# A change to a kernel

A Trainium2 kernel in raw Bass. Each change is traced through the code before it is run; then its result is given, and at the end why.

## The inputs

From the reference program:

~~~python
D_MODEL = 1024
BATCH = 1
SEQ = 256
DEPTH = 2
CHUNK = 64
Q_BLOCK = 128
RMS_EPS = 1e-6
FOX_HEADS = 4
FOX_HEAD_DIM = 64
DSA_HEADS = 4
DSA_HEAD_DIM = 64
DSA_KV_RANK = 128
IDX_HEADS = 8
IDX_HEAD_DIM = 32
IDX_TOPK = 256
RWKV_HEADS = 8
RWKV_HEAD_DIM = 64
RWKV_W_LORA = 64
RWKV_A_LORA = 64
RWKV_V_LORA = 32
RWKV_G_LORA = 128
RWKV_LN_EPS = 64e-5
FOX_W = FOX_HEADS * FOX_HEAD_DIM
DSA_W = DSA_HEADS * DSA_HEAD_DIM
RWKV_W = RWKV_HEADS * RWKV_HEAD_DIM
N_BRANCH = 3
GATE_W = N_BRANCH * D_MODEL
D_FF_DENSE = 2816
N_EXPERTS = 8
TOP_K_EXPERTS = 2
D_FF_EXPERT = 3584
FOX_COLS = (FOX_W, FOX_W, FOX_W, FOX_HEADS)
DSA_COLS = (DSA_W, DSA_KV_RANK, IDX_HEADS * IDX_HEAD_DIM, IDX_HEAD_DIM, IDX_HEADS)
RWKV_COLS = (RWKV_W, RWKV_W, RWKV_W, RWKV_W_LORA, RWKV_A_LORA, RWKV_G_LORA)
FOX_IN = sum(FOX_COLS)
DSA_IN = sum(DSA_COLS)
RWKV_IN = sum(RWKV_COLS)
D_IN = FOX_IN + DSA_IN + RWKV_IN + GATE_W
kernel_name = "hybrid_fox_dsa_rwkv7_moe_trunk"
~~~

The reference program's inputs, by name, type and shape:

~~~text
x: float32 [1, 256, 1024]
w_in: float32 [2, 1024, 6316]
b_gate: float32 [2, 3072]
g_mix: float32 [2, 1024]
fox_f_bias: float32 [2, 4]
dsa_kv_norm: float32 [2, 128]
dsa_w_uk: float32 [2, 4, 64, 128]
dsa_w_uv: float32 [2, 4, 128, 64]
rwkv_mu: float32 [2, 1792]
rwkv_w0: float32 [2, 512]
rwkv_w_up: float32 [2, 64, 512]
rwkv_a0: float32 [2, 512]
rwkv_a_up: float32 [2, 64, 512]
rwkv_g_up: float32 [2, 128, 512]
rwkv_k_k: float32 [2, 512]
rwkv_k_a: float32 [2, 512]
rwkv_r_k: float32 [2, 8, 64]
rwkv_ln_g: float32 [2, 512]
rwkv_ln_b: float32 [2, 512]
vres_down: float32 [1, 1024, 32]
vres_mu: float32 [1, 32]
vres_up: float32 [1, 32, 512]
vres_v0: float32 [1, 512]
p_fox: float32 [2, 256, 1024]
p_dsa: float32 [2, 256, 1024]
p_rwkv: float32 [2, 512, 1024]
w_out: float32 [2, 1024, 1024]
g_ffn: float32 [2, 1024]
ffn_w_gate: float32 [1, 1024, 2816]
ffn_w_up: float32 [1, 1024, 2816]
ffn_w_down: float32 [1, 2816, 1024]
router_w: float32 [1, 1024, 8]
router_b: float32 [1, 8]
moe_w_gate: float32 [1, 8, 1024, 3584]
moe_w_up: float32 [1, 8, 1024, 3584]
moe_w_down: float32 [1, 8, 3584, 1024]
g_final: float32 [1024]
~~~

## The kernel

This version passes the check below. Parts that the changes do not touch are left out, as marked.

~~~python
from contextlib import ExitStack
import concourse.bass as bass
from concourse import mybir
F32 = mybir.dt.float32
I32 = mybir.dt.int32
ALU = mybir.AluOpType
ACT = mybir.ActivationFunctionType
AX = mybir.AxisListType.X
P = 128
D = 1024
KD = D // P
T = 256
NT = T // P
DEPTH = 2
CHUNK = 64
EPS = 1e-6
FH, DH, RH, IH = 4, 4, 8, 8
HD = 64
TOPK = min(256, T // 4)
W_FOX = FH * HD
W_DSA = DH * HD
W_RW = RH * HD
KV = 128
# ... lines 24 to 27 left out
FF = 2816
NE = 8
FFE = 3584
NITEM = 16
LN_EPS = 64e-5
DECAY = 0.6065306597126334
NEG = -1e30
SLOT = KD * 512
CAP = 96
NG = CAP // 32
HALVES = ((0, 512), (2048, 384))
NLOAD = 24
def trunk(nc, a, out):
    ctx = ExitStack()
    with ctx:
# ... lines 43 to 45 left out
        def place(name, shape, at=None, dt=F32):
            n = 4
            for s in shape[1:]:
                n *= s
            if at is None:
                at = cursor[0]
                cursor[0] = (at + n + 31) // 32 * 32
            assert at + n <= end, (name, at + n, end)
            return nc.alloc_sbuf_tensor_at(name, shape, dt, offset=at)
        def overlay(at, limit, items):
            made = {}
            for name, shape in items:
                n = 4
                for s in shape[1:]:
                    n *= s
                made[name] = place(name, shape, at)
                at += (n + 31) // 32 * 32
                assert at <= limit, (name, at, limit)
            return made
        ident = place("ident", [P, P])
# ... lines 66 to 74 left out
        cst = place("cst", [P, 8])
        rs = place("rs", [P, T])
        VA = place("VA", [P, P])
        VB = place("VB", [P, 64])
        fbias = place("fbias", [4, DEPTH])
        vlmu = place("vlmu", [32, 1])
        vl = place("vl", [32, T])
        lora0 = cursor[0]
        w_lora = place("w_lora", [P, DEPTH, W_RW])
# ... lines 84 to 86 left out
        w_uk = place("w_uk", [P, DEPTH, 2, KV])
# ... lines 88 to 96 left out
        NS, NSE = 3, 8
        slots = [place(f"slot{i}", [P, SLOT], ring0 + i * SLOT * 4) for i in range(NSE)]
        moe0 = ring0 + NSE * SLOT * 4
        r1 = ring0 + NS * SLOT * 4
        L1 = [("raw", [P, 15, T + 1]), ("sg", [P, 4, T]), ("cum", [P, 4, 2, P + 1]),
              ("ep", [P, 4, 2, P + 1]), ("em", [P, 4, 2, P])]
        n1 = 32768
# ... lines 104 to 113 left out
        mx, aa, kk, kp, bb = (R2[n] for n in ("mx", "aa", "kk", "kp", "bb"))
# ... lines 115 to 117 left out
        r3 = r2 + n2
# ... lines 119 to 129 left out
                                   ("rel", [P, 2, 512]), ("dq", [P, 2, T])])
        L0, L1b, PT0, PT1, fq, fk, fv, ql, ol, rel, dq = (A3[n] for n in (
            "L0", "L1", "PT0", "PT1", "fq", "fk", "fv", "ql", "ol", "rel", "dq"))
        A1 = overlay(r1 + 15424, r1 + n1, [("fz", [4, T]), ("ft", [4, T]), ("F8", [4, T]),
                                           ("nF8", [4, T]), ("cc", [P, T]), ("ccs", [P, T]),
                                           ("cn", [P, T]), ("ct", [P, NT, P]), ("iq", [P, 2, T]),
                                           ("ik", [P, T]), ("iw", [P, NT, IH]), ("rels", [P, 2, T])])
        fz, ft, F8, nF8, cc, ccs, cn, ct, iq, ik, iw, rels = (A1[n] for n in (
            "fz", "ft", "F8", "nF8", "cc", "ccs", "cn", "ct", "iq", "ik", "iw", "rels"))
        A2 = overlay(r2 + 14336, r2 + n2, [("sc", [P, NT, T]), ("wk", [P, NT, T]), ("eq", [P, NT, T]),
                                           ("cs", [P, NT, T]), ("m8", [P, NT, 8]), ("cnt", [P, NT]),
                                           ("st", [P, 4, 4, 4]),
                                           ("crin", [P, T]), ("wrep", [P, KD, P])])
        sc, wk, eq, cs, m8, cnt, st, crin, wrep = (A2[n] for n in (
            "sc", "wk", "eq", "cs", "m8", "cnt", "st", "crin", "wrep"))
        r4 = r3 + n3
        R4 = overlay(r4, end, [("vf", [P, 4, T]), ("oF", [P, 2, T]), ("oD", [P, 2, T])])
# ... lines 147 to 156 left out
        E = overlay(moe0, end, [("ht", [P, NT, D]), ("xg", [P, KD, CAP]), ("Ys", [P, NG, 256]),
# ... lines 158 to 169 left out
        F = overlay(lora0, lora1, [("gs", [P, NG, 512]), ("av", [P, NG, 512])])
        gs, av = F["gs"], F["av"]
        aT = place("aT", [P, NG, 4, P], sq0)
        banks = [ctx.enter_context(nc.psum_tensor(f"bank{i}", [P, 512], F32)) for i in range(8)]
        def sem(name):
            return ctx.enter_context(nc.semaphore(name))
        S = {n: sem(n) for n in (
# ... lines 177 to 181 left out
            "rel_used", "hid_sig", "hid_ready", "gates_in", "hT_done", "route", "route_e", "route_x",
            "route_g", "route_n", "route_c", "route_t", "sel_item",
            "out_tok", "stored", "vector_step", "scalar_step", "pool_step",
            "tab_ready", "y_item", "yscat", "down_done", "fin_ready", "x_final", "pa_half", "ik_w",
            "slots_used", "gate_full", "gs_done", "up_full", "av_done", "t_full", "aT_done", "d_full",
            "ys_act", "ys_dve", "xg_full", "xg_done", "spt_full", "spt_done", "s_full", "x_done")}
        slot_full = [sem(f"slot_full{i}") for i in range(NSE)]
        bank_full = [sem(f"bank_full{i}") for i in range(8)]
        bank_done = [sem(f"bank_done{i}") for i in range(8)]
        def need(eng, name, value):
            assert value > 0
            eng.wait_ge(S[name], value)
        def stepper(eng, name):
            n = [0]
            def step(ins):
                ins.then_inc(S[name], 1)
                n[0] += 1
            def sync():
                if n[0]:
                    eng.wait_ge(S[name], n[0])
            return step, sync
# ... lines 203 to 205 left out
        def open_bank(pe, name):
            b = turn[0] % 8
            turn[0] += 1
            if fills[b]:
                pe.wait_ge(bank_done[b], fills[b])
            fills[b] += 1
            filling[name] = (b, fills[b])
            return banks[b]
        def close_bank(ins, name):
            ins.then_inc(bank_full[filling[name][0]], 1)
        def take(eng, name):
            b, n = filling[name]
            eng.wait_ge(bank_full[b], n)
            return banks[b]
        def done(ins, name):
            ins.then_inc(bank_done[filling[name][0]], 1)
        def need_sb(eng, name):
            b, n = filling[name]
            eng.wait_ge(bank_done[b], n)
        sturn = [0]
        loads = [0] * NSE
        load_at = {}
        def open_slot(pe, name):
            s = sturn[0] % NS
            sturn[0] += 1
            loads[s] += 1
            load_at[name] = (s, loads[s])
            pe.wait_ge(slot_full[s], 16 * loads[s])
            return slots[s]
        released = {}
        def free_slot(name, bank_name):
            b, n = filling[bank_name]
            released[name] = (bank_full[b], n)
        w_in = a["w_in"]
        def c3(t, k, n):
            return t[:, 0:k * n].rearrange("p (k n) -> p k n", k=k)
        def v2(bank):
            return bank[:, :].rearrange("p (m t) -> p m t", m=2)
        def v4(bank):
            return bank[:, :].rearrange("p (m t) -> p m t", m=4)
        block = ctx.enter_context(nc.Block())
        DOWN0 = FF // 512 + 1
        GI = 2
        DI = FF // 512
        loop_fill = {}
        @block.tensor
        def _(pe):
# ... lines 253 to 264 left out
                        k = 4 * g + j
                        ins = nc.tensor.transpose(b[:, j, :], xt[:, tt, k * P:(k + 1) * P], ident[:, :])
                    close_bank(ins, n)
            need(pe, "smallw_in", 16 * 12)
            def norm(n):
                b = open_bank(pe, f"ss{n}")
                need(pe, "sq_ready", n + 1)
                for k in range(KD):
                    ins = mm(b[:, 0:T], ones[:, :], sq[:, k, :], start=k == 0, stop=k == KD - 1)
                close_bank(ins, f"ss{n}")
                need(pe, "h_ready", KD * (n + 1))
            def unit(o, w, c, n, rhs=h, nk=KD):
                for k in range(nk):
                    ins = mm(o, w[:, k, c:c + n], rhs[:, k, :], start=k == 0, stop=k == nk - 1)
                return ins
            def pair(name, w, c, wide=P):
                b = v2(open_bank(pe, name))
                unit(b[:, 0, :], w, c, P)
                ins = unit(b[:, 1, :], w, c + P, P)
                close_bank(ins, name)
                return ins
            def tokens(o, w, c, n):
                for tt in range(NT):
                    for k in range(KD):
                        ins = mm(o[:, tt, 0:n], h[:, k, tt * P:(tt + 1) * P], w[:, k, c:c + n],
                                 start=k == 0, stop=k == KD - 1)
                return ins
            def probs_t(nm):
                need(pe, "p_ready", 2 * (2 * l + (nm == "d")) + 1)
                n = f"{l}{nm}t0"
# ... lines 295 to 305 left out
            for l in range(DEPTH):
                L = f"{l}"
# ... lines 308 to 313 left out
                b = v2(open_bank(pe, L + "fv"))
                close_bank(tokens(b, w, 0, 256), L + "fv")
                b = open_bank(pe, L + "ff")
                ins = unit(b[0:4, 0:T], w, 256, 4)
                close_bank(ins, L + "ff")
                b = v2(open_bank(pe, L + "cc"))
                wn = c3(open_slot(pe, L + "w2"), KD, 384)
# ... lines 321 to 336 left out
                need_sb(pe, L + "iq")
                need_sb(pe, L + "ik")
                for qt in range(NT):
                    nk = P * (qt + 1)
                    for r in range(4):
                        n = f"{l}rel{qt}{r}"
                        b = open_bank(pe, n)
                        o = 32 * r
                        for j in range(2):
                            ins = mm(b[:, j * nk:(j + 1) * nk], iq[o:o + 32, j, qt * P:(qt + 1) * P],
                                     ik[o:o + 32, 0:nk], start=True, stop=True)
                        close_bank(ins, n)
                b = open_bank(pe, L + "css")
                need(pe, "css", l + 1)
                close_bank(mm(b[:, 0:T], ones[:, :], ccs[:, :], start=True, stop=True), L + "css")
                need_sb(pe, L + "dq")
                for j in range(2):
                    b = v2(open_bank(pe, f"{l}ql{j}"))
                    for g in range(2):
                        ins = mm(b[:, g, :], w_uk[64 * j:64 * j + 64, l, g, :], dq[64 * j:64 * j + 64, g, :],
                                 start=True, stop=True)
                    close_bank(ins, f"{l}ql{j}")
                w = c3(open_slot(pe, L + "w4"), KD, 512)
                pair(L + "r0", w, 0)
                pair(L + "r1", w, 256)
                free_slot(L + "w4", L + "r1")
                need_sb(pe, L + "fq")
                need_sb(pe, L + "fk")
                need(pe, "fox_F", l + 1)
                def fox_scores(o, hh, qt, nk):
                    p0 = 64 * (hh % 2)
                    one_h = ident[0:4, hh:hh + 1]
                    mm(o, fq[p0:p0 + 64, hh // 2, qt * P:(qt + 1) * P], fk[p0:p0 + 64, hh // 2, 0:nk],
                       start=True, stop=False)
                    mm(o, F8[:, qt * P:(qt + 1) * P], one_h.broadcast_to([4, nk]), start=False, stop=False)
                    return mm(o, one_h.broadcast_to([4, P]), nF8[:, 0:nk], start=False, stop=True)
                for qt in range(NT):
                    for odd in range(2):
                        n = f"{l}fl{2 * qt + odd}"
                        b = v2(open_bank(pe, n))
                        for j in range(2):
                            ins = fox_scores(b[:, j, 0:P * (qt + 1)], 2 * j + odd, qt, P * (qt + 1))
                        close_bank(ins, n)
                w = c3(open_slot(pe, L + "w5"), KD, 512)
                pair(L + "k0", w, 0)
                pair(L + "k1", w, 256)
# ... lines 383 to 386 left out
                need_sb(pe, L + "fv")
                for i in range(3):
                    need_sb(pe, f"{l}ft{i}")
                b = v2(open_bank(pe, L + "fo"))
                for hh in range(4):
                    p0 = 64 * (hh % 2)
                    o = b[p0:p0 + 64, hh // 2, :]
                    mm(o, fv[:, 0, hh * 64:hh * 64 + 64], PT0[:, hh, :], start=True, stop=False)
                    ins = mm(o[:, P:T], fv[:, 1, hh * 64:hh * 64 + 64], PT1[:, hh, :], start=False, stop=True)
                close_bank(ins, L + "fo")
                pair(L + "v1", w, 256)
                free_slot(L + "w6", L + "v1")
# ... lines 399 to 436 left out
                close_bank(ins, L + "do")
                need(pe, "tanh_ready", 2 * l + 1)
                for g in range(2):
                    b = v2(open_bank(pe, f"{l}zw{g}"))
                    for j in range(2):
                        c = (2 * g + j) * P
                        ins = mm(b[:, j, :], w_lora[0:64, l, c:c + P], mx[0:64, 12, :], start=True, stop=True)
                    close_bank(ins, f"{l}zw{g}")
                for g in range(2):
                    b = v2(open_bank(pe, f"{l}za{g}"))
                    for j in range(2):
                        c = (2 * g + j) * P
                        ins = mm(b[:, j, :], w_lora[64:128, l, c:c + P], mx[64:128, 12, :], start=True, stop=True)
                    close_bank(ins, f"{l}za{g}")
                need(pe, "tanh_ready", 2 * l + 2)
                for g in range(2):
                    b = v2(open_bank(pe, f"{l}zg{g}"))
# ... lines 454 to 587 left out
                with pe.Fori(0, GI) as i:
                    for s in range(3):
                        si = (sturn[0] + s) % NS
                        pe.wait_ge(slot_full[si], i * 16 + 16 * (loads[si] + 1))
                        w = c3(slots[si], KD, 512)
                        for g in range(2):
# ... lines 594 to 711 left out
            for bi in range(8):
                pe.wait_ge(bank_done[bi], fills[bi])
            pe.wait_ge(S["tab_ready"], 2)
            items = pe.value_load(tab[0:1, NITEM:NITEM + 1], min_val=1, max_val=NITEM - 1)
            def gather():
                for half in range(2):
                    b = banks[half]
                    for j in range(4):
                        m = 4 * half + j
                        for tt in range(NT):
                            ins = mm(b[:, j * CAP:(j + 1) * CAP], ht[:, tt, m * P:(m + 1) * P], Sl[:, tt, :],
                                     start=tt == 0, stop=tt == NT - 1)
                    ins.then_inc(S["xg_full"], 1)
            pe.wait_ge(S["sel_item"], 1)
            gather()
            with pe.Fori(0, items) as i:
                def slot(n):
                    si, r = n % NSE, n // NSE
                    pe.wait_ge(slot_full[si], i * 48 + 16 * (loads[si] + r + 1))
                    return slots[si]
                def project(full, n0, width, b0, free):
# ... lines 733 to 745 left out
                def turned(half):
                    nb_ = HALVES[half][1] // P
                    for g in range(NG):
                        pe.wait_ge(S["av_done"], i * 6 + (3 + 3 * half + g + 1))
                        for b in range(nb_):
                            ins = nc.tensor.transpose(banks[3 + g][:, b * P:(b + 1) * P], av[:, g, b * P:(b + 1) * P],
                                                      ident[:, :])
                        ins.then_inc(S["t_full"], 1)
# ... lines 754 to 769 left out
                def gate_bank(g):
                    if g == 0:
                        pe.wait_ge(S["xg_done"], i * 2 + 2)
                    elif g == 2:
                        pe.wait_ge(S["x_done"], i * 4 + 1)
                def up_bank(g):
                    pe.wait_ge(S["x_done"], i * 4 + (g + 2))
                def gate_bank_again(g):
                    pe.wait_ge(S["gs_done"], i * 6 + (g + 1))
# ... lines 779 to 810 left out
            for k in range(KD):
                ins = mm(banks[7][:, 0:T], ones[:, :], sq[:, k, :], start=k == 0, stop=k == KD - 1)
            ins.then_inc(S["y_item"], 1)
            need(pe, "h_ready", KD * (n + 1))
            for tt in range(NT):
                for g in range(2):
                    b = v4(banks[2 * tt + g])
                    for j in range(4):
                        k = 4 * g + j
                        ins = nc.tensor.transpose(b[:, j, :], h[:, k, tt * P:(tt + 1) * P], ident[:, :])
                    ins.then_inc(S["yscat"], 1)
        @block.sync
        def _(sp):
            def vec(tile, row, ap):
                n = ap.shape[0]
                sp.dma_start(rows[row:row + n, tile, :], ap).then_inc(S["rows_in"], 16)
            def lk(ap):
                return ap.rearrange("l (k p) -> (l k) p", p=P)
# ... lines 829 to 844 left out
            def load(name, width, views):
                s, n = load_at[name]
                if (s, n - 1) in before:
                    sm, v = before[(s, n - 1)]
                    sp.wait_ge(sm, v)
                for i, (dst, src) in enumerate(views(slots[s])):
                    assert i == 0
                    sp.dma_start(dst, src).then_inc(slot_full[s], 16)
            before = {load_at[n]: released[n] for n in released}
            def columns(l, c0, n):
                src = w_in[l].rearrange("(k p) n -> p k n", p=P)[:, :, c0:c0 + n]
                return lambda t: [(c3(t, KD, n), src)]
            small = [
                (fbias[:, :], a["fox_f_bias"].rearrange("l h -> h l")),
                (vlmu[:, :], a["vres_mu"].rearrange("o c -> c o")),
                (w_lora[0:64, :, :], a["rwkv_w_up"].rearrange("l r c -> r l c")),
                (w_lora[64:128, :, :], a["rwkv_a_up"].rearrange("l r c -> r l c")),
# ... lines 862 to 870 left out
            for l in range(DEPTH):
                L = f"{l}"
                load(L + "w0", 512, columns(l, FOX0, 512))
                load(L + "w1", 260, columns(l, FOX0 + 512, 260))
                load(L + "w2", 384, columns(l, DSA0, 384))
                if l == 0:
                    for dst, src in small:
                        sp.dma_start(dst, src, allow_slow_non_contiguous=True).then_inc(S["smallw_in"], 16)
                load(L + "w3", 296, columns(l, DSA0 + 384, 296))
                load(L + "w4", 512, columns(l, RW0, 512))
# ... lines 881 to 889 left out
                with sp.Fori(0, GI) as i:
                    for s in range(3):
                        si = (st0 + s) % NS
                        src = wv[:, :, bass.ds(i * 1536 + (GATE0 + 512 * s), 512)]
                        bi = 2 * s + 1
                        sp.wait_ge(bank_full[bi], i + fl[bi])
                        sp.dma_start(c3(slots[si], KD, 512), src).then_inc(slot_full[si], 16)
                for s in range(3):
                    si = (st0 + s) % NS
                    before[(si, ld[si] + GI)] = (bank_full[2 * s + 1], fl[2 * s + 1] + GI)
                def branch(parts):
                    def views(t):
                        return parts(t)
                    return views
# ... lines 904 to 906 left out
                w = c3(slots[s], 4, D)
                sp.dma_start(w[:, 0:2, :], a["p_fox"][l].rearrange("(k p) n -> p k n", p=P)).then_inc(S["pa_half"], 16)
                sp.dma_start(w[:, 2:4, :], a["p_dsa"][l].rearrange("(k p) n -> p k n", p=P)).then_inc(slot_full[s], 16)
                load(L + "pb", 512, lambda t: [(c3(t, 4, D), a["p_rwkv"][l].rearrange("(k p) n -> p k n", p=P))])
                for s in range(2):
                    src = a["w_out"][l].rearrange("(k p) n -> p k n", p=P)[:, :, 512 * s:512 * s + 512]
                    load(f"{l}wo{s}", 512, lambda t: [(c3(t, KD, 512), src)])
                if l == 0:
# ... lines 915 to 922 left out
                    with sp.Fori(0, DI) as i:
                        srcs = [wg[:, :, bass.ds(i * 512, 512)], wu[:, :, bass.ds(i * 512, 512)],
                                wd[:, bass.ds(i * 4, 4), :]]
                        sp.wait_ge(bank_full[1], fl[1] + i)
                        sp.dma_start(c3(slots[sl3[0]], KD, 512), srcs[0]).then_inc(slot_full[sl3[0]], 16)
                        sp.wait_ge(bank_full[3], fl[3] + i)
                        sp.dma_start(c3(slots[sl3[1]], KD, 512), srcs[1]).then_inc(slot_full[sl3[1]], 16)
                        sp.wait_ge(S["down_done"], i)
                        sp.dma_start(c3(slots[sl3[2]], 4, D), srcs[2]).then_inc(slot_full[sl3[2]], 16)
                    c0 = DI * 512
                    sp.wait_ge(bank_full[1], fl[1] + DI)
                    sp.dma_start(c3(slots[sl3[0]], KD, 256), wg[:, :, c0:FF]).then_inc(slot_full[sl3[0]], 16)
                    sp.wait_ge(bank_full[3], fl[3] + DI)
                    sp.dma_start(c3(slots[sl3[1]], KD, 256), wu[:, :, c0:FF]).then_inc(slot_full[sl3[1]], 16)
                    sp.wait_ge(S["down_done"], DI)
                    sp.dma_start(c3(slots[sl3[2]], 2, D), wd[:, c0 // P:FF // P, :]).then_inc(slot_full[sl3[2]], 16)
                    before[(sl3[0], ld[sl3[0]] + DI + 1)] = (bank_full[0], fl[0] + DI + 1)
                    before[(sl3[1], ld[sl3[1]] + DI + 1)] = (bank_full[2], fl[2] + DI + 1)
# ... lines 941 to 946 left out
            def expert(e, free):
                n = 0
                for t_, half in ((mg, 0), (mu, 0), (mg, 1), (md, 0), (mu, 1), (md, 1)):
                    c0, width = HALVES[half]
                    nb_ = width // P
                    for q in range(4):
# ... lines 953 to 959 left out
                        free(n)
                        sp.dma_start(dst, src.rearrange("o p k n -> (o p) k n")).then_inc(slot_full[n % NSE], 16)
                        n += 1
            def first_free(n):
                if n >= NSE:
                    sp.wait_ge(S["slots_used"], n - NSE + 1)
            expert(0, first_free)
            sp.wait_ge(S["tab_ready"], 2)
            rest = sp.value_load(tab[0:1, NITEM + 1:NITEM + 2], min_val=1, max_val=NITEM - 1)
            with sp.Fori(0, rest) as i:
                e = sp.value_load(tab[0:1, bass.ds(i + 1, 1)], min_val=0, max_val=NE - 1)
                def free(n):
                    sp.wait_ge(S["slots_used"], i * NLOAD + (NLOAD + n - NSE + 1))
# ... lines 973 to 977 left out
        def _(gp):
            count, sync = stepper(gp, "pool_step")
            def step(ins):
                count(ins)
                sync()
            sel = nc.gpsimd.affine_select
            step(nc.gpsimd.memset(ident[:, :], 0.0))
            step(nc.gpsimd.memset(ones[:, :], 1.0))
            step(nc.gpsimd.memset(blk[:, :], 0.0))
            step(nc.gpsimd.memset(upper[:, :, :], 1.0))
# ... lines 988 to 1028 left out
            sync()
            nc.gpsimd.memset(cst[:, 5:6], 0.0).then_inc(S["consts"], 1)
            for l in range(DEPTH):
                s_, n_ = load_at[f"{l}w3"]
                gp.wait_ge(slot_full[s_], 16 * n_)
                src = c3(slots[s_], KD, 296)[:, :, 256:288]
                for q in range(4):
                    ins = nc.gpsimd.tensor_copy(wrep[:, :, 32 * q:32 * q + 32], src)
                    if q < 3:
                        step(ins)
                ins.then_inc(S["ik_w"], 1)
                need(gp, "ar_ready", l + 1)
                need_sb(gp, f"{l}vt1")
# ... lines 1042 to 1055 left out
        def _(act):
            A = nc.scalar.activation
            step, sync = stepper(act, "scalar_step")
            need(act, "consts", 1)
            need(act, "smallw_in", 16 * 12)
            def copy(o, i, scale=1.0):
                return A(o, i, ACT.Copy, scale=scale)
            def evac(name, o, sel=lambda b: b[:, :], scale=1.0):
                b = take(act, name)
                done(copy(o, sel(b), scale), name)
            def norm_sq(n):
                need(act, "x_ready", n + 1)
                A(sq[:, :, :], x[:, :, :], ACT.Square, scale=1 / 32).then_inc(S["sq_ready"], 1)
            def norm_std(n):
                b = take(act, f"ss{n}")
                done(A(rs[:, :], b[:, 0:T], ACT.Sqrt, bias=cst[:, 1:2]), f"ss{n}")
            def exps(n, l):
                for part, buf in enumerate((L0, L1b)):
                    need(act, "max_ready", 2 * n + part + 1)
                    for hh in range(4):
                        A(buf[:, hh, :], buf[:, hh, :], ACT.Exp, bias=st[:, 2 * (n % 2) + part, 1, hh:hh + 1],
                          scale=0.125, accum_out=st[:, 2 * (n % 2) + part, 2, hh:hh + 1]
                          ).then_inc(S["exp_ready"], 1)
            for l in range(DEPTH):
                L = f"{l}"
# ... lines 1081 to 1083 left out
                evac(L + "fk", fk[:, :, :], v2)
                evac(L + "fv", fv[:, :, :], v2)
                b = take(act, L + "ff")
                done(A(fz[:, :], b[0:4, 0:T], ACT.Identity, bias=fbias[:, l:l + 1]), L + "ff")
                b = take(act, L + "cc")
                step(A(cc[:, :], b[:, 0:T], ACT.Copy))
                A(ccs[:, :], b[:, 0:T], ACT.Square, scale=KV ** -0.5).then_inc(S["css"], 1)
                need(act, "css", l + 1)
                done(A(ccs[0:1, 0:1], ccs[0:1, 0:1], ACT.Copy), L + "cc")
# ... lines 1093 to 1096 left out
                need(act, "fox_z", l + 1)
                A(ft[:, :], ft[:, :], ACT.Exp, scale=-1.0).then_inc(S["fox_e"], 1)
                need(act, "fox_e", l + 1)
                A(ft[:, :], ft[:, :], ACT.Ln, bias=cst[0:4, 4:5]).then_inc(S["fox_l"], 1)
                for i in range(8):
                    n = f"{l}rel{i // 4}{i % 4}"
                    b = take(act, n)
# ... lines 1104 to 1133 left out
                need(act, "shift_ready", 2 * l + 1)
                A(mx[0:64, 12, :], mx[0:64, 12, :], ACT.Tanh).then_inc(S["tanh_ready"], 1)
                A(mx[:, 13, :], mx[:, 13, :], ACT.Sigmoid).then_inc(S["tanh_ready"], 1)
                for nm, o, v0 in (("zw", sg, 70), ("za", aa, 78)):
                    for g in range(2):
# ... lines 1139 to 1179 left out
                with act.Fori(0, GI) as i:
                    for bi in range(6):
                        act.wait_ge(bank_full[bi], i + (fl[bi] + 1))
                        b = v2(banks[bi])
                        for j in range(2):
# ... lines 1185 to 1190 left out
                if l == 0:
                    fl, _, _ = loop_fill["d"]
                    def silu(i, nf):
                        for g in range(nf // 2):
                            act.wait_ge(bank_full[g], i + (fl[g] + 1))
                            act.wait_ge(bank_done[2 + g], i + fl[2 + g])
                            A(hsig[:, 2 * g:2 * g + 2, :], v2(banks[g]), ACT.Silu).then_inc(bank_done[g], 1)
                    with act.Fori(0, DI) as i:
# ... lines 1199 to 1204 left out
            for tt in range(NT):
                for g in range(2):
                    evac(f"ht{tt}{g}", ht[:, tt, 512 * g:512 * g + 512])
            act.wait_ge(S["tab_ready"], 2)
            items = act.value_load(tab[0:1, NITEM:NITEM + 1], min_val=1, max_val=NITEM - 1)
            with act.Fori(0, items) as i:
                def silu(half):
                    width = HALVES[half][1]
                    for g in range(NG):
                        if g < NG - 1:
                            act.wait_ge(S["gate_full"], i * 4 + (2 * half + g + 1))
                        else:
                            act.wait_ge(S["slots_used"], i * NLOAD + (4, 12)[half])
                        act.wait_ge(S["av_done"], i * 6 + (3 * half + g + 1))
                        A(gs[:, g, 0:width], banks[g][:, 0:width], ACT.Silu).then_inc(S["gs_done"], 1)
                def turned(half):
                    width = HALVES[half][1]
                    for g in range(NG):
                        act.wait_ge(S["t_full"], i * 6 + (3 * half + g + 1))
                        A(aT[:, g, 0:width // P, :], banks[3 + g][:, 0:width].rearrange("p (b c) -> p b c", c=P),
                          ACT.Copy).then_inc(S["aT_done"], 1)
# ... lines 1226 to 1238 left out
            need(act, "y_item", 1)
            A(rs[:, :], banks[7][:, 0:T], ACT.Sqrt, bias=cst[:, 1:2]).then_inc(S["fin_ready"], 1)
            for tt in range(NT):
                need(act, "yscat", 2 * tt + 1)
                A(xt[:, tt, 0:512], banks[2 * tt][:, :], ACT.Copy).then_inc(S["out_tok"], 1)
        @block.vector
        def _(dve):
            V = nc.vector
            tt_ = V.tensor_tensor
            step, sync = stepper(dve, "vector_step")
            def col(t, c):
                return t[:, c:c + 1]
# ... lines 1251 to 1259 left out
                for g in range(2):
                    need_sb(dve, f"x{t}{g}")
            need(dve, "consts", 1)
            need(dve, "smallw_in", 16 * 12)
            V.memset(cst[:, 6:7], 0.0).then_inc(S["x_ready"], 1)
            def norm(n, g0):
                need_sb(dve, f"ss{n}")
                step(V.reciprocal(rs[:, :], rs[:, :]))
                sync()
                for k in range(KD):
                    V.scalar_tensor_tensor(out=h[:, k, :], in0=x[:, k, :], scalar=col(VA, g0 + k), in1=rs[:, :],
                                           op0=ALU.mult, op1=ALU.mult).then_inc(S["h_ready"], 1)
            def scores(l, nm, n, mask):
                for part, (buf, nk) in enumerate(((L0, P), (L1b, T))):
                    s_ = st[:, 2 * (n % 2) + part]
# ... lines 1275 to 1282 left out
                    sync()
                    V.tensor_scalar(s_[:, 1, :], s_[:, 0, :], -0.125, None, ALU.mult).then_inc(S["max_ready"], 1)
                for part, (buf, nk) in enumerate(((L0, P), (L1b, T))):
                    s_ = st[:, 2 * (n % 2) + part]
# ... lines 1287 to 1291 left out
            for l in range(DEPTH):
                L = f"{l}"
                norm(2 * l, 8 * l)
                step(V.memset(raw[:, :, 0:1], 0.0))
                need_sb(dve, L + "ff")
# ... lines 1297 to 1304 left out
                step(V.tensor_scalar(nF8[:, :], F8[:, :], -8.0, None, ALU.mult))
                V.tensor_scalar(F8[:, :], F8[:, :], 8.0, None, ALU.mult).then_inc(S["fox_F"], 1)
                need_sb(dve, L + "iw")
                for i in range(8):
# ... lines 1309 to 1327 left out
                need_sb(dve, L + "cc")
# ... lines 1329 to 1373 left out
                def shift(t0, t1, last=None):
                    step(tt_(mx[:, t0:t1, :], raw[:, t0:t1, 0:T], raw[:, t0:t1, 1:], ALU.subtract))
                    sync()
                    for t in range(t0, t1):
                        ins = V.scalar_tensor_tensor(out=mx[:, t, :], in0=mx[:, t, :], scalar=col(VA, 42 + 14 * l + t),
                                                     in1=raw[:, t, 1:], op0=ALU.mult, op1=ALU.add)
                        if last and t == t1 - 1:
                            ins.then_inc(S[last], 1)
                        else:
                            step(ins)
# ... lines 1384 to 1392 left out
                else:
                    V.memset(cst[:, 7:8], 0.0).then_inc(S["shift_ready"], 1)
                need_sb(dve, L + "v1")
                shift(4, 8)
# ... lines 1397 to 1403 left out
                if l == 0:
                    step(V.tensor_copy(vf[:, :, :], mx[:, 8:12, :]))
                    V.memset(cst[:, 7:8], 0.0).then_inc(S["v_ready"], 1)
                else:
                    need_sb(dve, L + "zv0")
# ... lines 1409 to 1412 left out
                    sync()
                    tt_(mx[:, 8:12, :], mx[:, 8:12, :], vf[:, :, :], ALU.add).then_inc(S["v_ready"], 1)
                    need(dve, "v_ready", l + 1)
                need_sb(dve, L + "zw0")
# ... lines 1417 to 1451 left out
                def hc(t):
                    return t.rearrange("p j (c t) -> p j c t", c=2)
# ... lines 1454 to 1548 left out
                    def hidden(i, nf):
                        for g in range(nf // 2):
                            dve.wait_ge(bank_full[2 + g], i + (fl[2 + g] + 1))
                            dve.wait_ge(bank_done[g], i + (fl[g] + 1))
                            tt_(hid[:, 2 * g:2 * g + 2, :], hsig[:, 2 * g:2 * g + 2, :], v2(banks[2 + g]),
                                ALU.mult).then_inc(bank_done[2 + g], 1)
# ... lines 1555 to 1616 left out
            V.tensor_copy(tab[0:1, NITEM + 1:NITEM + 2], more[:, :]).then_inc(S["tab_ready"], 1)
# ... lines 1618 to 1628 left out
            V.tensor_copy(tab[0:1, 0:NITEM], ebc[0:1, 0, :]).then_inc(S["tab_ready"], 1)
# ... lines 1630 to 1643 left out
            def pick(i):
                for t in range(NT):
                    ins = V.tensor_scalar(Sl[:, t, :], iota[:, 0:CAP], posI[:, t, bass.ds(i, 1)], None, ALU.is_equal)
                return ins
# ... lines 1648 to 1656 left out
                def act_up(half):
                    width = HALVES[half][1]
                    for g in range(NG):
                        if g < NG - 1:
                            dve.wait_ge(S["up_full"], i * 4 + (2 * half + g + 1))
                        else:
                            dve.wait_ge(S["slots_used"], i * NLOAD + (8, 20)[half])
                        dve.wait_ge(S["gs_done"], i * 6 + (3 * half + g + 1))
                        tt_(av[:, g, 0:width], gs[:, g, 0:width], banks[3 + g][:, 0:width],
                            ALU.mult).then_inc(S["av_done"], 1)
# ... lines 1667 to 1694 left out
_INS = ["x", "w_in", "b_gate", "g_mix", "fox_f_bias", "dsa_kv_norm", "dsa_w_uk", "dsa_w_uv", "rwkv_mu",
# ... lines 1696 to 1699 left out
def kernel(**inputs):
# ... lines 1701 to 1706 left out
    for name in _INS:
        v = _np.ascontiguousarray(inputs[name])
        arrays[f"in_{name}"] = v
        aps[name] = nc.dram_tensor(f"in_{name}", v.shape, _mybir.dt.from_np(v.dtype), kind="ExternalInput").ap()
    o = nc.dram_tensor("out_0", (1, T, D), F32, kind="ExternalOutput").ap()
# ... lines 1712 to 1715 left out
~~~

## The check

Each version is built for the chip and then run in the instruction-level simulator with its race detector on. The run must end, and the outputs must be finite and agree with the reference within bounds. A version can fail by a data race, a semaphore race, a deadlock, NaN or inf, wrong values, a read of memory that it has not written, or a refusal by the build. The simulator fills memory that was never written with NaN and refuses most reads of bytes that still belong to an earlier tile. The race detector takes semaphore waits and drains, with what follows from them, as order. Queue order serves between TensorE's matmuls and transposes, except in the row-tile case below; on another engine it does not order a compute instruction's write after an earlier compute instruction's read, whatever the distance. It also counts as data races, when nothing orders them, two engines on one PSUM bank and 32-partition quadrant, reads included; two matmuls from different row tiles of one tiling mode into one bank and quadrant; and two Pool instructions in which different Q7 cores both read or both write the same 16 partitions, the cores being counted from each operand's start partition. A wait on an engine's compute instruction covers its earlier compute instructions. Most reads of SBUF or PSUM bytes last written under another tensor's name are refused, padding included.

## Change 1, to the kernel above

~~~diff
--- before.py
+++ after.py
@@ -76,7 +76,7 @@
         rs = place("rs", [P, T])
         VA = place("VA", [P, P])
         VB = place("VB", [P, 64])
-        fbias = place("fbias", [4, DEPTH])
+        fbias = place("fbias", [P, DEPTH])
         vlmu = place("vlmu", [32, 1])
         vl = place("vl", [32, T])
         lora0 = cursor[0]
@@ -130,8 +130,8 @@
                                    ("rel", [P, 2, 512]), ("dq", [P, 2, T])])
         L0, L1b, PT0, PT1, fq, fk, fv, ql, ol, rel, dq = (A3[n] for n in (
             "L0", "L1", "PT0", "PT1", "fq", "fk", "fv", "ql", "ol", "rel", "dq"))
-        A1 = overlay(r1 + 15424, r1 + n1, [("fz", [4, T]), ("ft", [4, T]), ("F8", [4, T]),
-                                           ("nF8", [4, T]), ("cc", [P, T]), ("ccs", [P, T]),
+        A1 = overlay(r1 + 15424, r1 + n1, [("fz", [P, T]), ("ft", [P, T]), ("F8", [P, T]),
+                                           ("nF8", [P, T]), ("cc", [P, T]), ("ccs", [P, T]),
                                            ("cn", [P, T]), ("ct", [P, NT, P]), ("iq", [P, 2, T]),
                                            ("ik", [P, T]), ("iw", [P, NT, IH]), ("rels", [P, 2, T])])
         fz, ft, F8, nF8, cc, ccs, cn, ct, iq, ik, iw, rels = (A1[n] for n in (
@@ -140,6 +140,7 @@
                                            ("cs", [P, NT, T]), ("m8", [P, NT, 8]), ("cnt", [P, NT]),
                                            ("st", [P, 4, 4, 4]),
                                            ("crin", [P, T]), ("wrep", [P, KD, P])])
+        wf = place("wf", [P, KD, P], r3 + 2048)
         sc, wk, eq, cs, m8, cnt, st, crin, wrep = (A2[n] for n in (
             "sc", "wk", "eq", "cs", "m8", "cnt", "st", "crin", "wrep"))
         r4 = r3 + n3
@@ -182,7 +183,7 @@
             "rel_used", "hid_sig", "hid_ready", "gates_in", "hT_done", "route", "route_e", "route_x",
             "route_g", "route_n", "route_c", "route_t", "sel_item",
             "out_tok", "stored", "vector_step", "scalar_step", "pool_step",
-            "tab_ready", "y_item", "yscat", "down_done", "fin_ready", "x_final", "pa_half", "ik_w",
+            "tab_ready", "y_item", "yscat", "down_done", "fin_ready", "x_final", "pa_half", "ik_w", "f_w",
             "slots_used", "gate_full", "gs_done", "up_full", "av_done", "t_full", "aT_done", "d_full",
             "ys_act", "ys_dve", "xg_full", "xg_done", "spt_full", "spt_done", "s_full", "x_done")}
         slot_full = [sem(f"slot_full{i}") for i in range(NSE)]
@@ -265,7 +266,7 @@
                         k = 4 * g + j
                         ins = nc.tensor.transpose(b[:, j, :], xt[:, tt, k * P:(k + 1) * P], ident[:, :])
                     close_bank(ins, n)
-            need(pe, "smallw_in", 16 * 12)
+            need(pe, "smallw_in", 16 * 13)
             def norm(n):
                 b = open_bank(pe, f"ss{n}")
                 need(pe, "sq_ready", n + 1)
@@ -314,7 +315,8 @@
                 b = v2(open_bank(pe, L + "fv"))
                 close_bank(tokens(b, w, 0, 256), L + "fv")
                 b = open_bank(pe, L + "ff")
-                ins = unit(b[0:4, 0:T], w, 256, 4)
+                need(pe, "f_w", l + 1)
+                ins = unit(b[:, 0:T], wf, 0, P)
                 close_bank(ins, L + "ff")
                 b = v2(open_bank(pe, L + "cc"))
                 wn = c3(open_slot(pe, L + "w2"), KD, 384)
@@ -338,24 +340,25 @@
                 need_sb(pe, L + "ik")
                 for qt in range(NT):
                     nk = P * (qt + 1)
-                    for r in range(4):
-                        n = f"{l}rel{qt}{r}"
-                        b = open_bank(pe, n)
-                        o = 32 * r
-                        for j in range(2):
-                            ins = mm(b[:, j * nk:(j + 1) * nk], iq[o:o + 32, j, qt * P:(qt + 1) * P],
+                    rb = [open_bank(pe, f"{l}rel{qt}{r}") for r in range(4)]
+                    for j in range(2):
+                        for r in range(4):
+                            o = 32 * r
+                            ins = mm(rb[r][:, j * nk:(j + 1) * nk], iq[o:o + 32, j, qt * P:(qt + 1) * P],
                                      ik[o:o + 32, 0:nk], start=True, stop=True)
-                        close_bank(ins, n)
+                            if j:
+                                close_bank(ins, f"{l}rel{qt}{r}")
                 b = open_bank(pe, L + "css")
                 need(pe, "css", l + 1)
                 close_bank(mm(b[:, 0:T], ones[:, :], ccs[:, :], start=True, stop=True), L + "css")
                 need_sb(pe, L + "dq")
-                for j in range(2):
-                    b = v2(open_bank(pe, f"{l}ql{j}"))
-                    for g in range(2):
-                        ins = mm(b[:, g, :], w_uk[64 * j:64 * j + 64, l, g, :], dq[64 * j:64 * j + 64, g, :],
+                qb = [v2(open_bank(pe, f"{l}ql{j}")) for j in range(2)]
+                for g in range(2):
+                    for j in range(2):
+                        ins = mm(qb[j][:, g, :], w_uk[64 * j:64 * j + 64, l, g, :], dq[64 * j:64 * j + 64, g, :],
                                  start=True, stop=True)
-                    close_bank(ins, f"{l}ql{j}")
+                        if g:
+                            close_bank(ins, f"{l}ql{j}")
                 w = c3(open_slot(pe, L + "w4"), KD, 512)
                 pair(L + "r0", w, 0)
                 pair(L + "r1", w, 256)
@@ -363,20 +366,24 @@
                 need_sb(pe, L + "fq")
                 need_sb(pe, L + "fk")
                 need(pe, "fox_F", l + 1)
-                def fox_scores(o, hh, qt, nk):
-                    p0 = 64 * (hh % 2)
-                    one_h = ident[0:4, hh:hh + 1]
-                    mm(o, fq[p0:p0 + 64, hh // 2, qt * P:(qt + 1) * P], fk[p0:p0 + 64, hh // 2, 0:nk],
-                       start=True, stop=False)
-                    mm(o, F8[:, qt * P:(qt + 1) * P], one_h.broadcast_to([4, nk]), start=False, stop=False)
-                    return mm(o, one_h.broadcast_to([4, P]), nF8[:, 0:nk], start=False, stop=True)
                 for qt in range(NT):
-                    for odd in range(2):
-                        n = f"{l}fl{2 * qt + odd}"
-                        b = v2(open_bank(pe, n))
-                        for j in range(2):
-                            ins = fox_scores(b[:, j, 0:P * (qt + 1)], 2 * j + odd, qt, P * (qt + 1))
-                        close_bank(ins, n)
+                    nk = P * (qt + 1)
+                    tq = slice(qt * P, (qt + 1) * P)
+                    fb = [v2(open_bank(pe, f"{l}fl{2 * qt + odd}")) for odd in range(2)]
+                    for j in range(2):
+                        for odd in range(2):
+                            r = slice(64 * odd, 64 * odd + 64)
+                            mm(fb[odd][:, j, 0:nk], fq[r, j, tq], fk[r, j, 0:nk], start=True, stop=False)
+                        for odd in range(2):
+                            r, c = slice(64 * odd, 64 * odd + 64), 64 * odd + 2 * j + odd
+                            mm(fb[odd][:, j, 0:nk], F8[r, tq], ident[r, c:c + 1].broadcast_to([64, nk]),
+                               start=False, stop=False)
+                        for odd in range(2):
+                            r, c = slice(64 * odd, 64 * odd + 64), 64 * odd + 2 * j + odd
+                            ins = mm(fb[odd][:, j, 0:nk], ident[r, c:c + 1].broadcast_to([64, P]), nF8[r, 0:nk],
+                                     start=False, stop=True)
+                            if j:
+                                close_bank(ins, f"{l}fl{2 * qt + odd}")
                 w = c3(open_slot(pe, L + "w5"), KD, 512)
                 pair(L + "k0", w, 0)
                 pair(L + "k1", w, 256)
@@ -388,11 +395,14 @@
                 for i in range(3):
                     need_sb(pe, f"{l}ft{i}")
                 b = v2(open_bank(pe, L + "fo"))
-                for hh in range(4):
-                    p0 = 64 * (hh % 2)
-                    o = b[p0:p0 + 64, hh // 2, :]
-                    mm(o, fv[:, 0, hh * 64:hh * 64 + 64], PT0[:, hh, :], start=True, stop=False)
-                    ins = mm(o[:, P:T], fv[:, 1, hh * 64:hh * 64 + 64], PT1[:, hh, :], start=False, stop=True)
+                for j in range(2):
+                    for hh in (2 * j, 2 * j + 1):
+                        p0 = 64 * (hh % 2)
+                        mm(b[p0:p0 + 64, j, :], fv[:, 0, hh * 64:hh * 64 + 64], PT0[:, hh, :], start=True, stop=False)
+                    for hh in (2 * j, 2 * j + 1):
+                        p0 = 64 * (hh % 2)
+                        ins = mm(b[p0:p0 + 64, j, P:T], fv[:, 1, hh * 64:hh * 64 + 64], PT1[:, hh, :],
+                                 start=False, stop=True)
                 close_bank(ins, L + "fo")
                 pair(L + "v1", w, 256)
                 free_slot(L + "w6", L + "v1")
@@ -437,17 +447,14 @@
                 close_bank(ins, L + "do")
                 need(pe, "tanh_ready", 2 * l + 1)
                 for g in range(2):
-                    b = v2(open_bank(pe, f"{l}zw{g}"))
+                    zb = [v2(open_bank(pe, f"{l}{nm}{g}")) for nm in ("zw", "za")]
                     for j in range(2):
                         c = (2 * g + j) * P
-                        ins = mm(b[:, j, :], w_lora[0:64, l, c:c + P], mx[0:64, 12, :], start=True, stop=True)
-                    close_bank(ins, f"{l}zw{g}")
-                for g in range(2):
-                    b = v2(open_bank(pe, f"{l}za{g}"))
-                    for j in range(2):
-                        c = (2 * g + j) * P
-                        ins = mm(b[:, j, :], w_lora[64:128, l, c:c + P], mx[64:128, 12, :], start=True, stop=True)
-                    close_bank(ins, f"{l}za{g}")
+                        for u, nm in enumerate(("zw", "za")):
+                            r = slice(64 * u, 64 * u + 64)
+                            ins = mm(zb[u][:, j, :], w_lora[r, l, c:c + P], mx[r, 12, :], start=True, stop=True)
+                            if j:
+                                close_bank(ins, f"{l}{nm}{g}")
                 need(pe, "tanh_ready", 2 * l + 2)
                 for g in range(2):
                     b = v2(open_bank(pe, f"{l}zg{g}"))
@@ -855,7 +862,8 @@
                 src = w_in[l].rearrange("(k p) n -> p k n", p=P)[:, :, c0:c0 + n]
                 return lambda t: [(c3(t, KD, n), src)]
             small = [
-                (fbias[:, :], a["fox_f_bias"].rearrange("l h -> h l")),
+                (fbias[0:4, :], a["fox_f_bias"].rearrange("l h -> h l")),
+                (fbias[64:68, :], a["fox_f_bias"].rearrange("l h -> h l")),
                 (vlmu[:, :], a["vres_mu"].rearrange("o c -> c o")),
                 (w_lora[0:64, :, :], a["rwkv_w_up"].rearrange("l r c -> r l c")),
                 (w_lora[64:128, :, :], a["rwkv_a_up"].rearrange("l r c -> r l c")),
@@ -1029,6 +1037,14 @@
             sync()
             nc.gpsimd.memset(cst[:, 5:6], 0.0).then_inc(S["consts"], 1)
             for l in range(DEPTH):
+                s_, n_ = load_at[f"{l}w1"]
+                gp.wait_ge(slot_full[s_], 16 * n_)
+                src = c3(slots[s_], KD, 260)[:, :, 256:260]
+                if l:
+                    need(gp, "merged", 4 * l)
+                step(nc.gpsimd.memset(wf[:, :, :], 0.0))
+                step(nc.gpsimd.tensor_copy(wf[:, :, 0:4], src))
+                nc.gpsimd.tensor_copy(wf[:, :, 64:68], src).then_inc(S["f_w"], 1)
                 s_, n_ = load_at[f"{l}w3"]
                 gp.wait_ge(slot_full[s_], 16 * n_)
                 src = c3(slots[s_], KD, 296)[:, :, 256:288]
@@ -1057,7 +1073,7 @@
             A = nc.scalar.activation
             step, sync = stepper(act, "scalar_step")
             need(act, "consts", 1)
-            need(act, "smallw_in", 16 * 12)
+            need(act, "smallw_in", 16 * 13)
             def copy(o, i, scale=1.0):
                 return A(o, i, ACT.Copy, scale=scale)
             def evac(name, o, sel=lambda b: b[:, :], scale=1.0):
@@ -1084,7 +1100,7 @@
                 evac(L + "fk", fk[:, :, :], v2)
                 evac(L + "fv", fv[:, :, :], v2)
                 b = take(act, L + "ff")
-                done(A(fz[:, :], b[0:4, 0:T], ACT.Identity, bias=fbias[:, l:l + 1]), L + "ff")
+                done(A(fz[:, :], b[:, 0:T], ACT.Identity, bias=fbias[:, l:l + 1]), L + "ff")
                 b = take(act, L + "cc")
                 step(A(cc[:, :], b[:, 0:T], ACT.Copy))
                 A(ccs[:, :], b[:, 0:T], ACT.Square, scale=KV ** -0.5).then_inc(S["css"], 1)
@@ -1097,7 +1113,7 @@
                 need(act, "fox_z", l + 1)
                 A(ft[:, :], ft[:, :], ACT.Exp, scale=-1.0).then_inc(S["fox_e"], 1)
                 need(act, "fox_e", l + 1)
-                A(ft[:, :], ft[:, :], ACT.Ln, bias=cst[0:4, 4:5]).then_inc(S["fox_l"], 1)
+                A(ft[:, :], ft[:, :], ACT.Ln, bias=cst[:, 4:5]).then_inc(S["fox_l"], 1)
                 for i in range(8):
                     n = f"{l}rel{i // 4}{i % 4}"
                     b = take(act, n)
@@ -1260,7 +1276,7 @@
                 for g in range(2):
                     need_sb(dve, f"x{t}{g}")
             need(dve, "consts", 1)
-            need(dve, "smallw_in", 16 * 12)
+            need(dve, "smallw_in", 16 * 13)
             V.memset(cst[:, 6:7], 0.0).then_inc(S["x_ready"], 1)
             def norm(n, g0):
                 need_sb(dve, f"ss{n}")
~~~

### Trace

1. Hunks in diff order.
   - `fbias` goes from [4, DEPTH] to [P, DEPTH].
   - `fz`, `ft`, `F8`, `nF8` go from 4 to P partitions.
   - New `wf` [P, 8, 128] sits at r3 + 2048, with new semaphore `f_w`.
   - `smallw_in` waits go from 192 to 208 on PE, ACT and DVE.
   - The `ff` product uses `wf` and fills all 128 partitions.
   - `rel`, `ql`, `fl`, `fo`, `zw`/`za` matmuls are interleaved, all but `fo` with several banks open.
   - The FoX bias terms contract over 64 rows instead of 4.
   - The bias is loaded twice, into rows 0:4 and 64:68.
   - Pool builds `wf`.
   - ACT reads all rows of the `ff` bank, `fbias` and `cst[:, 4:5]`.

2. Space. `place` counts only `shape[1:]`, so `fbias` stays 8 bytes per partition and `fz` and its three neighbours stay 1024 each. No offset moves. `wf` takes 8 × 128 × 4 = 4096 bytes at an explicit address and leaves the cursor alone.

3. Small loads. One entry became two, so the list gives one more increment of 16. 16*12 = 192 becomes 16*13 = 208 in all three printed waits, and the count agrees.

4. Who writes `wf` before PE reads it? Pool waits for slot w1, then does memset, copy to 0:4 and copy to 64:68. The first two pass through `step`, which counts and then syncs, so each is complete before the next. The last increments `f_w` to l + 1. PE has `need(pe, "f_w", l + 1)` before `unit(b[:, 0:T], wf, 0, P)`. All 128 columns are defined: four weights at 0, four at 64, zero elsewhere. This closes.

5. Can slot w1 be refilled under Pool's copy? The line naming its release bank is left out. PE's `ff` matmuls come after `f_w`, so a release on `ff` or a later bank covers the copy.

6. `wf` against the r3 overlay. `L0` is 4 × 128 × 4 = 2048 bytes if it stands first, which puts `wf` over `L1`. Layer 0 writers of `L1` consume `fl` banks, and PE fills those after `ff`; a wait on that bank covers the earlier `ff` reads. In layer 1, `need(gp, "merged", 4)` stands before the memset. The increments of `merged` are left out, as is the placing of the dense buffers, so that side stays partly open.

7. PSUM for `rel`. Let rel00 be turn t. Four banks open at t..t+3, then t+4..t+7. rel13 needs the occupant of t-1, which comes before any `rel`. No opened bank waits for a bank in its own unclosed group. Each r writes its own bank, so the four row tiles never share one. `ql0` at t+9 and `ql1` at t+10 wait for rel01 and rel02, closed long before. `r0` and `r1` take t+11 and t+12, and the first `fl` pair takes t+13 and t+14, waiting for rel11 and rel12. No cycle appears.

8. `fl` row tiles. Bank `fb[0]` receives only rows 0:64, from `fq`, `F8` and `ident` alike; `fb[1]` receives only rows 64:128. The Trainium skill's page on PSUM says different row tiles writing one bank and quadrant collide; each bank here sees one row tile. `start=True` for j = 1 clears the bank's written bits, but the j = 0 group has already received all three matmuls, so no sum is lost.

9. One-hot indices. For odd = 1, j = 1, c = 64 + 2 + 1 = 67, inside rows 64:128, the row of head 3 in the second copy. For odd = 0, j = 1, c = 2, head 2. The choice is right provided the other 63 rows are finite, since the zeros of `ident` multiply them.

10. `fo`. Column tiles at 0 and 64 with full-row contraction write separate quadrants. For j = 0 both starts precede both accumulations, in different quadrants; each accumulation adds to its own half. The j = 1 starts clear bits of finished groups only.

11. `zw`/`za`. The bank order becomes zw0, za0, zw1, za1. Names map to banks in `filling`, so ACT's order zw0, zw1, za0, za1 still finds them. PE waits for none of these within the block. Rows 0:64 go to `zb[0]` and rows 64:128 to `zb[1]`. This closes too.

12. Are the other 63 rows of step 9 finite? The matmul gives zeros in partitions 4..63 and 68..127 of the `ff` bank. ACT then runs `A(fz[:, :], b[:, 0:T], ACT.Identity, bias=fbias[:, l:l + 1])`, and the bias is a [128, 1] operand read per partition.

13. Who writes `fbias`? The `small` entries write `fbias[0:4, :]` and `fbias[64:68, :]`. The diff adds no memset of it; Pool's new instructions touch `wf` only. Before the change the tensor had four partitions, all filled by the DMA, so nothing needed to fill more. Part of Pool's setup is left out, but the diff does not alter it. An old memset of the whole four-row `fbias` would have been pointless beside the DMA that fills it. Partitions 4..63 and 68..127 are therefore never written: 120 partitions.

14. What follows? At l = 0 ACT waits for `smallw_in` 208, which covers eight rows, and for the `ff` bank. The bias read then takes unwritten bytes, which the simulator holds as NaN. Were it to continue, 0 + NaN would put NaN in `fz` rows 4..63, and from there it would reach `ft` and `F8`. `F8[r, tq]` against `ident[r, c:c + 1]` would add NaN × 0 = NaN into every `fl` logit. No schedule avoids this.

15. `cst[:, 4:5]` for the Ln is also widened from 4 rows. Its memset is in left-out lines; `cst[:, 5:6]` and its neighbours are set over all partitions. It comes later than the bias read in any case.

16. Weighing. The bank interleaving and the `wf` handshake hold on the printed lines. The certain fault is the 128-partition read of `fbias`, with 120 partitions unwritten, met at layer 0's first gate activation. Its first form should be the read of unwritten memory; NaN in the logits is the same fault further on and the nearest alternative label. The forecast is a failure by uninitialised read.

Verdict before the run: it reads memory that it has not written, or goes out of bounds (chance of passing: 6 in 100).

### Result

The version read memory that it had not written, or went out of bounds.

~~~text
RuntimeError: Attempt to read data for sbuf tensor fbias_63 (id: 20) accessed memory that's partially uninitialized
~~~

## Trying a fix

Steps 12 to 14 found this fault: `fbias_63` in the message is the bias operand `fbias[:, l:l + 1]`, partially uninitialized in the 120 partitions outside 0:4 and 64:68. Pool must zero `fbias` first, and SP must wait for that before its two bias loads.

~~~diff
--- before.py
+++ after.py
@@ -883,4 +883,5 @@
                 load(L + "w2", 384, columns(l, DSA0, 384))
                 if l == 0:
+                    need(sp, "pool_step", 1)
                     for dst, src in small:
                         sp.dma_start(dst, src, allow_slow_non_contiguous=True).then_inc(S["smallw_in"], 16)
@@ -990,4 +991,5 @@
                 sync()
             sel = nc.gpsimd.affine_select
+            step(nc.gpsimd.memset(fbias[:, :], 0.0))
             step(nc.gpsimd.memset(ident[:, :], 0.0))
             step(nc.gpsimd.memset(ones[:, :], 1.0))
~~~

All 128 bias rows are then written. `pool_step` 1 counts only the `fbias` memset, and later steps follow its own sync, so the loads cannot race it. Counts of 208 and all offsets stay. Extra rows become finite and meet zeros of `ident`. The remaining risk is a hidden second fault: unprinted gate lines limited to four rows, or the placing of `wf` over buffers whose other uses are left out. Chance of passing: 70 in 100.

The patched version passed the check.

The run confirms that zeroing `fbias` before its loads clears the refused read, and no second fault showed; the patched version was not run on a chip. This cures the fault and keeps the whole change. SP now issues its small loads, and what follows them, only after the first memset. "Pool must zero `fbias`" is too strong: another engine that writes SBUF could do it, if SP waits. The forecast's remaining risk concerned left-out lines.

## Why change 1 failed

The deciding rule is the check's: the memory of a per-partition bias must be written before it is read, and it is read on every partition that the instruction covers. Before the change the tensor and the instruction both had four partitions, and the one bias load filled them all.

On a chip the spare rows would hold leftovers (not run). They go through `fz` and the gate arithmetic, partly left out, into `F8` and `nF8`, where zeros of `ident` multiply them. Finite leftovers that stay finite vanish; one that is NaN, or overflows on the way, could spoil the logits. Harm therefore depends on the leftover bytes.

The trace in hindsight. The forecast was right. Step 13 decided it: it set the two four-row loads against the full-height read of step 12. Step 6 guessed at the place of `L0` and at who writes `L1`, and rested on left-out increments of `merged`; step 5 rested on an unseen release line; step 15 on the unseen memset of `cst[:, 4:5]`. The patched version leaves all three as they were, so its pass settles these doubts for the check. It likewise bears out the bank turns of step 7, the row tiles of step 8 and the order in step 11. The NaN path of step 14 was not run, since the read was refused first.

To carry over. When a tensor and the instruction reading it are widened from a few partitions to all 128, compare the partitions that its loads write with those that the read covers, bias operands included. If a memset that fills the rest also covers the loaded partitions, check that the loads wait for it; in every case check that the reader is ordered after it.
